# A change to a kernel

A Trainium2 kernel in raw Bass. Each change is traced through the code before it is run; then its result is given, and at the end why.

## The inputs

From the reference program:

~~~python
D_MODEL = 1024
BATCH = 1
SEQ = 512
DEPTH = 2
CHUNK = 64
D_FF = 2816
FFN_RES = 0.5
D_CONV = D_MODEL // 2
CONV_A_WIDTH = 31
N_HEADS_B = 8
HEAD_DIM = 64
D_ATTN = N_HEADS_B * HEAD_DIM
Q_BLOCK = 128
CONV_C_WIDTH = 3
D_SHORT = D_MODEL
N_EVEN = (DEPTH + 1) // 2
N_ODD = DEPTH // 2
D_IN_EVEN = 2 * D_CONV + 3 * D_ATTN + N_HEADS_B
D_IN_ODD = 3 * D_SHORT
EPS = 1e-6
kernel_name = "hybrid_conformer_fox_shortconv_trunk"
_drawn_inputs = setup_inputs
def setup_inputs(seed: int = 0) -> dict:
    key = jax.random.key(seed)
    ks = iter(jax.random.split(key, 32))
    f32 = jnp.float32
    def nrm(shape, fan_in):
        return jax.random.normal(next(ks), shape, f32) * (fan_in ** -0.5)
    def gain(shape):
        return 1.0 + 0.02 * jax.random.normal(next(ks), shape, f32)
    return {
        "x": jax.random.normal(next(ks), (BATCH, SEQ, D_MODEL), f32),
        "ffn1_norm": gain((DEPTH, D_MODEL)),
        "ffn1_w_gate": nrm((DEPTH, D_MODEL, D_FF), D_MODEL),
        "ffn1_w_up": nrm((DEPTH, D_MODEL, D_FF), D_MODEL),
        "ffn1_w_down": nrm((DEPTH, D_FF, D_MODEL), D_FF),
        "mix_norm": gain((DEPTH, D_MODEL)),
        "ffn2_norm": gain((DEPTH, D_MODEL)),
        "ffn2_w_gate": nrm((DEPTH, D_MODEL, D_FF), D_MODEL),
        "ffn2_w_up": nrm((DEPTH, D_MODEL, D_FF), D_MODEL),
        "ffn2_w_down": nrm((DEPTH, D_FF, D_MODEL), D_FF),
        "ev_w_in": nrm((N_EVEN, D_MODEL, D_IN_EVEN), D_MODEL),
        "ev_b_f": jax.random.uniform(next(ks), (N_EVEN, N_HEADS_B), f32, 1.0, 5.0),
        "ev_conv_w": nrm((N_EVEN, CONV_A_WIDTH, D_CONV), CONV_A_WIDTH),
        "ev_conv_b": 0.01 * jax.random.normal(next(ks), (N_EVEN, D_CONV), f32),
        "ev_conv_norm": gain((N_EVEN, D_CONV)),
        "ev_q_norm": gain((N_EVEN, HEAD_DIM)),
        "ev_k_norm": gain((N_EVEN, HEAD_DIM)),
        "ev_w_out": nrm((N_EVEN, D_CONV + D_ATTN, D_MODEL), D_CONV + D_ATTN),
        "od_w_in": nrm((N_ODD, D_MODEL, D_IN_ODD), D_MODEL),
        "od_conv_w": nrm((N_ODD, CONV_C_WIDTH, D_SHORT), CONV_C_WIDTH),
        "od_w_out": nrm((N_ODD, D_SHORT, D_MODEL), D_SHORT),
    }
def setup_inputs(seed=0):
    import zlib
    import numpy as np
    out = dict(_drawn_inputs(seed))
    spreads = {}
    factors = {'ffn1_norm': 3.495,
     'ffn2_norm': 4.824,
     'ev_conv_b': 5.274,
     'ev_conv_norm': 4.657,
     'ev_q_norm': 8.0,
     'ev_k_norm': 8.0}
    for name, (base, spread) in spreads.items():
        noise = np.random.default_rng([zlib.crc32(name.encode()), seed]).standard_normal(out[name].shape)
        drawn = base * np.exp(spread * noise) if base else spread * noise
        out[name] = __import__('jax').numpy.asarray(drawn.astype(out[name].dtype))
    for name, factor in factors.items():
        out[name] = (out[name] * factor).astype(out[name].dtype)
    return out
~~~

## The kernel

This version passes the check below. Parts that the changes do not touch are left out, as marked.

~~~python
import math
from contextlib import ExitStack
import concourse.bass as bass
from concourse import mybir
P = 128
# ... lines 6 to 11 stand in the diff
        self.groups = units // 4
        self.norm = more.get("norm")
        self.next_norm = more.get("next_norm")
        self.gate = more.get("gate")
        self.source = more.get("source")
        self.weights = more.get("weights")
        self.factor = more.get("factor", 1.0)
        self.next = None
def plan(phases):
    unit = pair = gate_act = h = 0
    for n, ph in enumerate(phases):
        ph.unit0, ph.pair0, ph.act0, ph.h0, ph.pair_end = unit, pair, gate_act, h, pair
# ... lines 24 to 28 left out
            if ph.gate == "silu":
                h += ph.units // 2
        if n:
# ... lines 32 to 38 stand in the diff
    FF = t_in["ffn1_w_gate"].shape[2]
    CONV = t_in["ev_conv_w"].shape[2]
    TAPS = t_in["ev_conv_w"].shape[1]
    TAPS_C = t_in["od_conv_w"].shape[1]
    HEADS = t_in["ev_b_f"].shape[1]
    HD = t_in["ev_q_norm"].shape[1]
    ATT = HEADS * HD
    KD, KF, TB = D // P, FF // P, S // P
    CB, AB = CONV // P, ATT // P
    HALF = KF // 2
    QK = 2 * AB
# ... lines 50 to 58 left out
    phases = plan(
# ... lines 60 to 73 left out
    base = -(-nc.sbuf_base // 64) * 64
    end = [base]
    def room(nbytes):
        at = end[0]
        end[0] += -(-nbytes // 32) * 32
        return at
    def at(name, shape, dt, offset):
        return nc.alloc_sbuf_tensor_at(name, shape, dt, offset=offset)
    def own(name, shape, dt=f32):
        return at(name, shape, dt, room(4 * math.prod(shape[1:])))
    ROW = 4 * S
# ... lines 85 to 89 left out
    h_hi, h_lo = at("h_hi", [P, KF, S], f32r, H), at("h_lo", [P, KF, S], f32r, H + KF * ROW)
    raw = own("raw", [P, 4, SLOT])
    w_hi, w_lo = own("w_hi", [P, 2, SLOT], f32r), own("w_lo", [P, 2, SLOT], f32r)
    rstd = own("rstd", [P, S])
    GATE, ACTED, SCALED, HID = room(2 * ROW), room(2 * ROW), room(ROW), room(ROW)
    gate = at("gate", [P, 2, S], f32, GATE)
# ... lines 96 to 107 stand in the diff
    V_CB, V_CN, V_OD = GAINS, GAINS + CB, GAINS + 2 * CB
    V_Q = V_OD + TAPS_C * KD
    NVEC = V_Q + 2
    vec = own("vec", [P, NVEC])
    conv_w = own("conv_w", [P, TAPS * CB])
    qk_gain = own("qk_gain", [P, 2])
# ... lines 114 to 128 left out
    VAT = H + 4 * AB * ROW
    v = at("v", [P, TB, ATT], f32, VAT)
    wf_hi, wf_lo = at("wf_hi", [P, KD, P], f32r, VAT), at("wf_lo", [P, KD, P], f32r, VAT + KD * P * 4)
    CAT = VAT + 2 * TB * ATT * 4
    cat_hi, cat_lo = at("cat_hi", [P, KD, S], f32r, CAT), at("cat_lo", [P, KD, S], f32r, CAT + KD * ROW)
    conv = at("conv", [P, CB, S], f32, CAT)
    qk_raw = at("qk_raw", [P, QK, S], f32, CAT + KD * ROW)
    AIN = CAT + 2 * KD * ROW
    a_in = at("a_in", [P, CB, S], f32, AIN)
# ... lines 138 to 143 left out
    NORM_AT = H + (AB + 2) * ROW
    h_rough = at("h_rough", [2 * HEADS, S], f32, NORM_AT)
    h_mean, h_log = (at(name, [2 * HEADS, S], f32, H + (2 * AB + 2 + n) * ROW)
                      for n, name in enumerate(("h_mean", "h_log")))
    head_rstd = [at(f"head_rstd{n}", [2 * HEADS, S], f32, H + (4 * AB - 2 + n) * ROW)
                 for n in range(2)]
# ... lines 150 to 161 stand in the diff
    pt = [[at(f"pt{par}{c}", [P, HALF_ROWS[c], WIDE], f32, PT[par] + c * TB * WIDE * 4)
           for c in range(2)] for par in range(2)]
    NPR = 8
    PROBS_B = PT[1] + sum(HALF_ROWS) * WIDE * 4
    assert PROBS_B + NPR // 2 * ROW <= XG + 2 * KD * ROW
    probs_a, probs_b = (at(name, [P, NPR // 2, S], f32, off)
                        for name, off in (("probs_a", CAT + KD * ROW), ("probs_b", PROBS_B)))
    y_hi, y_lo = at("y_hi", [P, KD, S], f32r, H), at("y_lo", [P, KD, S], f32r, H + KD * ROW)
    c_in = at("c_in", [P, KD, S], f32, H + 2 * KD * ROW)
    c_out = at("c_out", [P, KD, S], f32, H + 3 * KD * ROW)
    fin = at("fin", [P, 2, S], f32, XG)
    out_rows = at("out_rows", [P, 2, TB, P], f32, XG + 2 * ROW)
    assert end[0] <= nc.sbuf_top, (end[0], nc.sbuf_top)
    DVE_TILES, ACT_TILES = [0, 2], [1, 3]
# ... lines 176 to 188 stand in the diff
    INV_AT, TURN_AT, PT_AT, PV_AT, OUT_AT = 1, 2, 3, 5, 8
    STEPS = TB * (AB - 1) + OUT_AT + 1
    LAST_IN_BANK = 7
# ... lines 192 to 201 left out
    A_SQ, A_SUM = [4, 5, 7, 13], PAIRS
# ... lines 203 to 207 left out
    def raws(ap):
        return ap.bitcast(f32)
    with ExitStack() as ctx:
        bank = [ctx.enter_context(nc.psum_tensor(f"bank{i}", [P, S], f32)) for i in range(BANKS)]
        def sem(name):
            return ctx.enter_context(nc.semaphore(name))
        x_arrived = [sem(f"x_arrived{i}") for i in range(4)]
        first_arrived, first_turned, first_ready = sem("first_arrived"), sem("first_turned"), sem("first_ready")
        tap_made, tap_added = sem("tap_made"), sem("tap_added")
        vec_arrived, conv_arrived, wf_arrived = sem("vec_arrived"), sem("conv_arrived"), sem("wf_arrived")
        w_arrived = [sem(f"w_arrived{i}") for i in range(4)]
        consts_ready, sel_ready, vec_turned, vec_ready = (
            sem("consts_ready"), sem("sel_ready"), sem("vec_turned"), sem("vec_ready"))
        qgain_ready, mask_cleared, identr_ready = (
            sem("qgain_ready"), sem("mask_cleared"), sem("identr_ready"))
        whi_ready, wlo_ready, unit_done = sem("whi_ready"), sem("wlo_ready"), sem("unit_done")
# ... lines 224 to 229 stand in the diff
        gate_scaled, gate_acted, gate_ready, pair_out = (
            sem("gate_scaled"), sem("gate_acted"), sem("gate_ready"), sem("pair_out"))
        hhi_ready, hlo_ready = sem("hhi_ready"), sem("hlo_ready")
# ... lines 233 to 242 left out
        radd_step = sem("radd_step")
        fan_ready, rsel_ready, rsel_step = sem("fan_ready"), sem("rsel_ready"), sem("rsel_step")
# ... lines 245 to 249 left out
        scores_done, max_ready, exp_done = sem("scores_done"), sem("max_ready"), sem("exp_done")
        probs_turned, pt_ready, pv_done = sem("probs_turned"), sem("pt_ready"), sem("pv_done")
        ohi_ready, olo_ready = sem("ohi_ready"), sem("olo_ready")
        conv_done, a_sq, a_added, a_sum = sem("conv_done"), sem("a_sq"), sem("a_added"), sem("a_sum")
# ... lines 254 to 265 left out
        def unit_view(ph, tensor, slot, at_=0):
# ... lines 267 to 273 left out
        def _(sp):
            def load(ph, g, u):
                if isinstance(ph.weights, tuple) and ph.kind == "pair":
                    gw, gc, uw, uc = ph.weights
                    src, c0 = (gw, gc) if u % 2 == 0 else (uw, uc)
                    rows = src.rearrange("(k p) n -> p k n", p=P)
                    src = rows[:, :, bass.ds(c0 + (g * 2 + u // 2) * P, P)]
                elif ph.kind == "resid" and ph.row_tiles == HALF:
                    rows = ph.weights.rearrange("(k p) n -> p k n", p=P)
# ... lines 283 to 290 left out
                else:
                    ww, c0 = ph.weights if isinstance(ph.weights, tuple) else (ph.weights, 0)
# ... lines 293 to 300 left out
            def load_vectors():
# ... lines 302 to 320 left out
                for r in range(0, P, P // 4):
                    sp.dma_start(b_f[r:r + HEADS, :], t_in["ev_b_f"].rearrange("o h -> h o")).then_inc(wf_arrived, 16)
# ... lines 323 to 344 left out
        def _(pool):
            pool.memset(ident[:, :], 0.0).then_inc(consts_ready, 1)
            pool.memset(ones[:, :], 1.0).then_inc(consts_ready, 1)
            pool.memset(sq_sum[:, :], 0.0).then_inc(sq_cleared, 1)
# ... lines 349 to 355 left out
            pool.affine_select(out=ident[:, :], in_=ident[:, :], compare_op=ALU.not_equal, fill=1.0, base=0,
                               pattern=[[-1, P]], channel_multiplier=1).then_inc(consts_ready, 1)
            pool.memset(head_sel[:, :, :], 0.0).then_inc(sel_ready, 1)
            pool.wait_ge(sel_ready, 1)
            for t in range(QK):
                for half in range(2):
# ... lines 362 to 371 stand in the diff
                    pool.memset(sq_sum[:, :], 0.0).then_inc(sq_cleared, 1)
                pool.wait_ge(sq_cleared, norm + 1)
                with pool.Fori(0, KD // 2) as g:
                    for half in range(2):
                        pool.wait_ge(sq_ready, g * 2 + (KD * norm + half + 1))
# ... lines 377 to 382 stand in the diff
                    b, shift = ACT_TILES[m // TAPS], m % TAPS
                    if shift == 0:
                        continue
                    p = m - m // TAPS - 1
# ... lines 387 to 395 stand in the diff
                def one(f, par):
                    src = gate if ph.gate == "none" else acted
                    if ph.gate == "none":
                        pool.wait_ge(gate_scaled, f + (ph.pair0 + 1))
                    else:
                        pool.wait_ge(gate_acted, f + (ph.act0 + 1))
                    if not isinstance(f, int) or ph.pair0 + f > 0:
                        pool.wait_ge(pair_out, f + ph.pair0)
                    pool.tensor_tensor(scaled[:, :], src[:, par, :], rstd[:, :], ALU.mult).then_inc(gate_ready, 1)
                one(0, 0)
                one(1, 1)
                if ph is A_GATE:
                    for f in range(2, n):
                        one(f, f % 2)
                        add_taps(ACT_TAPS_A[2 * f - 4])
                        add_taps(ACT_TAPS_A[2 * f - 3])
                else:
                    with pool.Fori(1, n // 2) as g:
                        for par in range(2):
                            one(g * 2 + par, par)
# ... lines 416 to 421 stand in the diff
                    pool.memset(raws(wf_lo[:, :, :]), 0.0).then_inc(wf_cleared, 1)
                if ph.kind == "pair":
                    gates(ph)
                if ph.kind == "single":
                    with pool.Fori(0, KD) as f:
                        pool.wait_ge(conv3_done, f + 1)
                        tile = c_out[:, bass.ds(f, 1), :]
                        pool.tensor_tensor(tile, tile, rstd[:, :].unsqueeze(1), ALU.mult).then_inc(y_gated, 1)
                if ph is A_GATE:
                    pool.wait_ge(pair_out, ph.pair0 + CB)
# ... lines 432 to 434 left out
                    for n in range(2):
                        for half in range(2):
                            view = head_fan[n][:, half::2, :].rearrange("r j (a c) -> r j a c", a=2)
                            pool.affine_select(out=view, in_=view, compare_op=ALU.not_equal, fill=1.0,
                                               base=-2 * (half * AB + n * AB // 2),
# ... lines 440 to 464 stand in the diff
                            i = 2 * (t - INV_AT) + 1
                            n = (tile_of(i)[1] + 1) * P
                            pool.wait_ge(inv_ready, t - INV_AT + 1)
# ... lines 468 to 480 stand in the diff
                if ph.kind in ("resid", "out") and ph.next_norm is not None:
                    if ph is A_OUT:
# ... lines 483 to 485 left out
        def _(act):
            act.dma_start(first_rows[:, :], t_in["ffn1_norm"].rearrange("l (k p) -> (l k) p", p=P))\
                .then_inc(first_arrived, 16)
            def split_hi(ph, g, u):
                if u >= 4 and isinstance(g, int) and g == ph.groups - 1:
                    ph, g, u = ph.next, 0, u - 4
                    if ph is None:
                        return
                n = ph.row_tiles * P
                i = ph.unit0 + u if not isinstance(g, int) else ph.unit0 + u + 4 * g
                if isinstance(g, int):
                    act.wait_ge(w_arrived[u % 4], 16 * (i // 4 + 1))
                    if ph.kind == "out" and i - ph.unit0 >= 2:
                        act.wait_ge(unit_done, i - 3)
                    elif i >= 2:
                        act.wait_ge(unit_done, i - 1)
                else:
                    act.wait_ge(w_arrived[u % 4], g * 16 + 16 * (i // 4 + 1))
                    act.wait_ge(unit_done, g * 4 + (i - 1))
                c0 = split_place(ph, u)
# ... lines 506 to 511 stand in the diff
                act.activation(xg_hi[:, one, :], x[:, one, :], ACT.Copy, scale=vec[:, bass.ds(j + GAIN_COL[norm], 1)])\
                    .then_inc(xhi_ready, 1)
                act.activation(sq[:, half:half + 1, :], x[:, one, :], ACT.Square).then_inc(sq_ready, 1)
# ... lines 515 to 521 left out
            def head_root(n):
                norm_root(qk_mean, n, h_mean[:, :], h_log[:, :], h_rough[:, :], head_rough)
                act.wait_ge(head_rough, n)
                act.activation(bank[4 + n][0:2 * HEADS, :], h_rough[:, :], ACT.Square).then_inc(qk_root, 1)
            def pair(ph):
                def group(g):
                    first = isinstance(g, int) and g == 0
                    for u in range(4):
                        f, par = g * 2 + u // 2, u // 2
                        if not (first and u in (1, 2)):
                            split_hi(ph, g, u + 2)
                        if first and u == 1:
                            split_hi(ph, g, 4)
                        if ph is A_GATE and first and u == 3:
                            act.wait_ge(wf_arrived, 16 * 5)
                            act.wait_ge(wf_cleared, 2)
# ... lines 538 to 545 stand in the diff
                            if not first:
                                act.wait_ge(gate_ready, f + (ph.pair0 - 1))
                            act.activation(acted[:, par, :], gate[:, par, :], func).then_inc(gate_acted, 1)
                        if ph is A_GATE and not first:
                            conv_taps(ACT_TAPS_A[u])
                        if u % 2 == 1 and ph.gate == "silu":
                            act.wait_ge(pair_out, f + (ph.pair0 + 1))
                            act.activation(h_hi[:, bass.ds(f, 1), :], hid[:, :], ACT.Copy).then_inc(hhi_ready, 1)
# ... lines 554 to 590 left out
            def send(j, par):
# ... lines 592 to 599 left out
                act.activation(out_rows[:, par, :, :], bank[6 + par][:, :].rearrange("p (t c) -> p t c", t=TB),
                               ACT.Copy).then_inc(out_staged, 1)
# ... lines 602 to 605 left out
            def conv_taps(n):
                for m in range(act_taps[0], min(act_taps[0] + n, TAPS * len(ACT_TILES))):
                    b, shift = ACT_TILES[m // TAPS], m % TAPS
                    k = TAPS - 1 - shift
                    wk = conv_w[:, k * CB + b:k * CB + b + 1]
                    if shift == 0:
                        act.wait_ge(pair_out, A_GATE.pair0 + b + 1)
                        act.activation(conv[:, b, :], a_in[:, b, :], ACT.Identity, scale=wk,
# ... lines 614 to 622 stand in the diff
                t = HEAD_ORDER[n]
                dst = q_hi if t < AB else k_hi
# ... lines 625 to 634 stand in the diff
                               scale=vec[:, V_CN + b:V_CN + b + 1]).then_inc(a_acted, 1)
                act.wait_ge(a_acted, b + 1)
                act.activation(cat_hi[:, b, :], a_act[b][:, :], ACT.Copy).then_inc(ahi_ready, 1)
            def attention(ph):
                for t in range(STEPS):
# ... lines 640 to 646 left out
                    if j is not None:
                        act.wait_ge(pv_done, 2 * j + 2)
                        act.activation(cat_hi[:, CB + j, :], bank[6 + j % 2][:, :], ACT.Copy).then_inc(ohi_ready, 1)
                    if 0 <= t - PT_AT < PAIRS:
                        for i in (2 * (t - PT_AT), 2 * (t - PT_AT) + 1):
                            qb, par, chunk = tile_of(i)[1], i % 2, i // 4
# ... lines 653 to 655 left out
                            c0 = qb % 2 * P
                            act.activation(pt[par][chunk % 2][:, 0:qb + 1, c0:c0 + P],
                                           bank[4 + par][:, 0:(qb + 1) * P].rearrange("p (k q) -> p k q", q=P),
                                           ACT.Copy).then_inc(pt_ready, 1)
                    if t < PAIRS:
                        for i in (2 * t, 2 * t + 1):
                            n = (tile_of(i)[1] + 1) * P
                            act.wait_ge(max_ready, i + 1)
                            if i >= NPR:
# ... lines 665 to 685 stand in the diff
            new_x(1, 1, 0)
            with act.Fori(1, KD // 2) as g:
                for half in range(2):
                    new_x(g * 2 + half, half, 0)
            split_hi(phases[0], 0, 1)
            for ph in phases:
# ... lines 692 to 695 left out
                elif ph.kind == "out":
                    merge(ph)
                elif ph.kind == "single":
                    for i in range(ph.units):
                        split_hi(ph, i // 4, i % 4 + 2)
# ... lines 701 to 706 stand in the diff
                    act.activation(qk_gain[:, 1:2], vec[:, V_Q + 1:V_Q + 2], ACT.Copy).then_inc(qgain_ready, 1)
                    for i in range(ph.units):
                        split_hi(ph, i // 4, i % 4 + 2)
                        act.wait_ge(qk_out, i + 1)
                        if i >= 4:
# ... lines 712 to 717 stand in the diff
                            act.activation(lf[3][:, :], lf[2][:, :], ACT.Ln, bias=1.0).then_inc(lf_log, 1)
                        if i == CUM_AT:
                            act.wait_ge(cum_ready, 1)
                            act.wait_ge(gate_ready, A_GATE.pair0 + CB)
                            act.activation(cum_r[:, :], cum[:, :], ACT.Copy).then_inc(cumhi_ready, 1)
# ... lines 723 to 748 left out
        def _(dve):
# ... lines 750 to 761 left out
            def split_lo(ph, g, u):
# ... lines 763 to 768 left out
                c0 = split_place(ph, u)
                dve.tensor_tensor(w_lo[:, u % 2, c0:c0 + n], raw[:, u % 4, 0:n], raws(w_hi[:, u % 2, c0:c0 + n]),
                                  ALU.subtract).then_inc(wlo_ready, 1)
            def xg_low(j, norm):
                dve.wait_ge(xhi_ready, j + (KD * norm + 1))
                one = bass.ds(j, 1)
                dve.scalar_tensor_tensor(xg_lo[:, one, :], x[:, one, :], vec[:, bass.ds(j + GAIN_COL[norm], 1)],
                                         raws(xg_hi[:, one, :]), ALU.mult, ALU.subtract).then_inc(xlo_ready, 1)
# ... lines 777 to 782 left out
            def conv_taps(n, late=False):
                for b, shift in tap_order[taps[0]:taps[0] + n]:
                    k = TAPS - 1 - shift
                    wk = conv_w[:, k * CB + b:k * CB + b + 1]
                    src = a_in[:, b, :] if late else bank[7][:, :]
                    if shift == 0:
                        if b == DVE_TILES[0]:
                            dve.wait_ge(pair_out, A_GATE.pair0 + b + 1)
                        else:
                            dve.wait_ge(conv_done, 1)
                            dve.tensor_copy(bank[7][:, :], a_in[:, b, :]).then_inc(conv_moved, 1)
                            dve.wait_ge(conv_moved, 1)
                        op = dve.tensor_scalar(conv[:, b, :], src, wk, vec[:, V_CB + b:V_CB + b + 1],
                                               ALU.mult, ALU.add)
                    else:
                        dve.wait_ge(step, tap_step[b])
                        op = dve.scalar_tensor_tensor(conv[:, b, shift:S], src[:, 0:S - shift], wk,
                                                      conv[:, b, shift:S], ALU.mult, ALU.add)
                    if k == 0:
                        op.then_inc(conv_done, 1)
                    else:
                        links[0] += 1
                        op.then_inc(step, 1)
                        tap_step[b] = links[0]
                taps[0] += n
            def pair(ph):
                def group(g):
                    first = isinstance(g, int) and g == 0
                    for u in range(4):
                        f, half = g * 2 + u // 2, u // 2
                        if ph is A_GATE and not first and u == 0:
                            dve.wait_ge(wfhi_ready, 1)
                            dve.tensor_tensor(gate_cols(wf_lo),
                                              wf_raw[:, :, :].unsqueeze(2).broadcast_to([P, KD, 4, HEADS]),
                                              raws(gate_cols(wf_hi)), ALU.subtract).then_inc(wflo_ready, 1)
# ... lines 818 to 821 left out
                        if first and u == 3 and ph is phases[0]:
                            dve.wait_ge(vec_turned, 2)
                            dve.tensor_copy(vec[:, FIRST:NVEC], bank[7][:, 0:NVEC - FIRST]).then_inc(vec_ready, 1)
                            dve.tensor_copy(conv_w[:, :], bank[7][:, P:P + TAPS * CB]).then_inc(vec_ready, 1)
# ... lines 826 to 847 left out
                        elif ph.gate == "sigmoid":
                            dst = bank[7][:, :] if f == DVE_TILES[0] else a_in[:, f, :]
# ... lines 850 to 1005 left out
            for j in range(KD + 1):
# ... lines 1007 to 1011 left out
                if j:
# ... lines 1013 to 1015 left out
                    dve.scalar_tensor_tensor(xg_lo[:, j - 1, :], bank[TURN_BANKS[(j - 1) % len(TURN_BANKS)]][:, :],
                                             vec[:, j - 1 + GAIN_COL[0]:j + GAIN_COL[0]], raws(xg_hi[:, j - 1, :]),
                                             ALU.mult, ALU.subtract).then_inc(xlo_ready, 1)
            split_lo(phases[0], 0, 1)
            for ph in phases:
# ... lines 1021 to 1026 left out
                elif ph.kind == "single":
                    for i in range(ph.units):
# ... lines 1029 to 1033 left out
                        dve.tensor_tensor(hid[:, :], bank[i % 4][:, :], c_out[:, i, :], ALU.mult).then_inc(y_out, 1)
# ... lines 1035 to 1037 left out
                elif ph.kind == "qk":
# ... lines 1039 to 1041 left out
                    for i in range(ph.units):
                        dve.wait_ge(unit_done, ph.unit0 + i + 1)
                        dve.tensor_tensor(qk_raw[:, i, :], bank[i % 4][:, :], rstd[:, :], ALU.mult).then_inc(qk_out, 1)
# ... lines 1045 to 1062 left out
                        if i == QK - 1:
                            dve.wait_ge(lorow_step, 3)
                            dve.wait_ge(cumhi_ready, 1)
                            dve.scalar_tensor_tensor(cum_r[:, :], cum[:, :], lo_row[:, 0:1], raws(cum_r[:, :]),
                                                     ALU.mult, ALU.subtract).then_inc(cumlo_ready, 1)
# ... lines 1068 to 1071 left out
        def _(pe):
# ... lines 1073 to 1085 left out
            def projection(ph, g, u, wait_x=False, before=None):
# ... lines 1087 to 1089 left out
                for k in range(KD):
                    if before:
                        before(k)
                    if wait_x:
                        pe.wait_ge(xlo_ready, KD * ph.norm + k + 1)
# ... lines 1095 to 1097 left out
            def pair(ph):
                def group(g):
                    first = isinstance(g, int) and g == 0
                    for u in range(4):
                        if not first:
                            pe.wait_ge((gate_scaled, pair_out)[u % 2], g * 2 + (ph.pair0 + u // 2 - 1))
# ... lines 1104 to 1106 left out
                        projection(ph, g, u, wait_x=first and u == 0, before=hook)
# ... lines 1108 to 1113 left out
                        if first and u == 1 and ph is phases[0]:
                            pe.wait_ge(first_ready, 1)
                            pe.wait_ge(vec_arrived, 16 * 9)
                            pe.transpose(bank[7][:, 0:NVEC - FIRST], vec_rows[:, :],
                                         ident[0:NVEC - FIRST, 0:NVEC - FIRST]).then_inc(vec_turned, 1)
# ... lines 1119 to 1130 stand in the diff
            def turn_x(j):
                n = len(TURN_BANKS)
                if j >= n:
# ... lines 1134 to 1147 left out
            def resid(ph):
# ... lines 1149 to 1151 left out
                def group(g):
                    first = isinstance(g, int) and g == 0
                    for u in range(4):
# ... lines 1155 to 1159 left out
                        for k in range(ph.row_tiles):
                            kk = part * ph.row_tiles + k
                            if first and j == 0:
                                if ph.source == "h":
                                    pe.wait_ge(hlo_ready, phases[phases.index(ph) - 1].h0 + kk + 1)
# ... lines 1165 to 1197 left out
            def merge(ph):
                for g in range(ph.groups):
                    for u in range(4):
                        pe.wait_ge(wlo_ready, 4 * g + ph.unit0 + u + 1)
                        merge_part(ph, g, u, [CB - 1] if g == 0 else list(range(CB)))
            def attention():
# ... lines 1204 to 1211 stand in the diff
                        pe.wait_ge(v_even, t)
                        pe.wait_ge(v_odd, t)
                    else:
# ... lines 1215 to 1217 left out
                    both = [(2 * j + par, slice(par * HD, (par + 1) * HD), bank[score_bank(2 * t + par)]) for par in range(2)]
                    for h, rows, dst in both:
                        pe.matmul(dst[:, 0:n], q_hi[rows, j, qs], k_hi[rows, j, 0:n], start=True, stop=False)
                    for h, rows, dst in both:
                        pe.matmul(dst[:, 0:n], q_hi[rows, j, qs], k_lo[rows, j, 0:n], start=False, stop=False)
# ... lines 1223 to 1236 stand in the diff
                        if i >= 2:
                            pe.wait_ge(pt_ready, i - 1)
                        n = tile_of(i)[1] + 1
# ... lines 1240 to 1258 left out
                for t in range(STEPS):
                    if t < PAIRS:
                        scores(t)
                    if t == A_SUM:
                        pe.wait_ge(exp_done, 2 * t - 2)
                        pe.wait_ge(a_added, CB - 1)
                        pe.matmul(bank[3][:, :], ones[:, :], sq_sum[:, :], start=True, stop=True).then_inc(a_sum, 1)
# ... lines 1266 to 1296 left out
            pe.transpose(bank[7][:, 0:FIRST], first_rows[:, :], ident[0:FIRST, 0:FIRST]).then_inc(first_turned, 1)
            for ph in phases:
# ... lines 1299 to 1304 left out
                elif ph.kind == "single":
                    for i in range(ph.units):
                        if i >= 4:
                            pe.wait_ge(y_out, i - 3)
                        else:
                            pe.wait_ge((gate_scaled, pair_out)[i % 2], ph.pair_end - 1 + i // 2)
                        projection(ph, i // 4, i % 4)
                elif ph.kind == "qk":
                    pe.wait_ge(rstd_ready, 2)
                    for tb in range(TB):
# ... lines 1315 to 1321 stand in the diff
                        else:
                            pe.wait_ge((gate_scaled, pair_out)[i % 2], A_GATE.pair0 + CB - 1 + i // 2)
# ... lines 1324 to 1329 left out
                elif ph.kind == "v":
                    for u in range(ph.units):
                        pe.wait_ge(wlo_ready, ph.unit0 + u + 1)
                        wh, wl = weights(ph, u)
                        for tb in range(TB):
                            if u == 0:
                                pe.wait_ge(qk_out, QK - TB + tb + 1)
# ... lines 1337 to 1350 left out
                    pe.wait_ge(rsel_ready, 2)
# ... lines 1352 to 1355 left out
def kernel(**inputs):
# ... lines 1357 to 1361 left out
    for name in _INS:
        a = np.ascontiguousarray(inputs[name])
        arrays[f"in_{name}"] = a
        t_in[name] = nc.dram_tensor(f"in_{name}", a.shape, mybir.dt.from_np(a.dtype), kind="ExternalInput").ap()
# ... lines 1366 to 1368 left out
~~~

## The check

Each version is built for the chip and then run in the instruction-level simulator with its race detector on. The run must end, and the outputs must be finite and agree with the reference within bounds. A version can fail by a data race, a semaphore race, a deadlock, NaN or inf, wrong values, a read of memory that it has not written, or a refusal by the build. The simulator fills memory that was never written with NaN and refuses most reads of bytes that still belong to an earlier tile.

## Change 1, to the kernel above

~~~diff
--- before.py
+++ after.py
@@ -6,6 +6,7 @@
 BANKS = 8
 EPS = 1e-6
 MASKED = -1.0e30
+LOG_EXP = "natural_log_exp_and_others"
 class Phase:
     def __init__(self, kind, units, row_tiles, **more):
         self.kind, self.units, self.row_tiles = kind, units, row_tiles
@@ -32,7 +33,7 @@
             phases[n - 1].next = ph
     return phases
 def trunk(nc, t_in, out):
-    f32, f32r = mybir.dt.float32, mybir.dt.float32r
+    f32, f32r, bf16 = mybir.dt.float32, mybir.dt.float32r, mybir.dt.bfloat16
     ACT, ALU, AX = mybir.ActivationFunctionType, mybir.AluOpType, mybir.AxisListType
     x_in = t_in["x"]
     _, S, D = x_in.shape
@@ -96,12 +97,14 @@
     acted = at("acted", [P, 2, S], f32, ACTED)
     scaled = at("scaled", [P, S], f32, SCALED)
     hid = at("hid", [P, S], f32, HID)
-    sq = own("sq", [P, 2, S])
+    SQ = room(2 * ROW)
+    sq, sum_hi, sum_lo = at("sq", [P, 2, S], f32, SQ), at("sum_hi", [P, S], f32r, SQ), at("sum_lo", [P, S], f32r, SQ + ROW)
     sq_sum = own("sq_sum", [P, S])
     cum = own("cum", [P, S])
     WIDE = 2 * P
-    ident, ones = own("ident", [P, P]), own("ones", [P, P])
-    ident_r, mask_r = own("ident_r", [P, P], f32r), own("mask_r", [P, P + WIDE], f32r)
+    ident, ones, ones_r = own("ident", [P, P]), own("ones", [P, P]), own("ones_r", [P, P], f32r)
+    mask = own("mask", [P, P])
+    ident_b, mask_b = at("ident_b", [P, P], bf16, room(2 * P)), at("mask_b", [P, P], bf16, room(2 * P))
     GAINS = 6 * KD
     GAIN_COL = [(n % 3 * 2 + n // 3) * KD for n in range(6)]
     FIRST = 2 * KD
@@ -150,12 +153,12 @@
     head_fan = [at(f"head_fan{n}", [2 * HEADS, AB, P], f32, off) for n, off in enumerate((VAT + 2 * KD * P * 4, AIN))]
     qk_nrm = at("qk_nrm", [P, 2, S], f32, ACTED)
     lf = [at(f"lf{i}", [P, S], f32, H + (AB + i) * ROW) for i in range(4)]
-    NPROD = 4
-    tap_prod = at("tap_prod", [P, NPROD, S], f32, CAT + CB * ROW)
+    tap_prod = [at(f"tap_prod{n}", [P, S], f32, off)
+                for n, off in enumerate([CAT + (CB + n) * ROW for n in range(4)] + [GATE, GATE + ROW, HID])]
     qk_sq_at = [sq[:, 0, :], sq[:, 1, :]] + [
         at(f"qk_sq{n}", [P, S], f32, VAT + 2 * KD * P * 4 + (2 + n) * ROW)[:, :] for n in range(2)]
-    row_sel = at("row_sel", [P, HEADS, P], f32r, GATE)
-    row_add = at("row_add", [P, HEADS, P // 2], f32r, HID)
+    SPAN = 16
+    row_sel, row_add = own("row_sel", [P, HEADS, SPAN], f32r), own("row_add", [P, HEADS, SPAN], f32r)
     cum_r = at("cum_r", [P, S], f32r, SCALED)
     HALF_ROWS = [TB, TB // 2]
     PT = [XG + sum(HALF_ROWS) * WIDE * 4 * par for par in range(2)]
@@ -176,13 +179,21 @@
     TAPS_A, TAPS_QK = [0, 4, 3, 4, 4, 4, 4, 4], [2, 2, 3, 2, 4, 1, 4, 1]
     assert sum(TAPS_A) + sum(TAPS_QK[:2]) == TAPS
     TAPS_V, TAPS_T = [2, 2, 2], 1
-    ACT_TAPS_A, ACT_TAPS_QK, ACT_TAPS_V = [3, 3, 4, 3], [0, 4, 4, 4, 4, 4, 5, 5], [2, 3, 2, 3, 3, 2]
+    ACT_TAPS_A, ACT_TAPS_QK, ACT_TAPS_V = [3, 3, 4, 3], [0, 4, 4, 4, 4, 4, 5, 5], [2, 3, 3, 3, 4, 4]
     ACT_TAPS_T = {t: 1 for t in range(1, 5)}
-    assert sum(ACT_TAPS_A + ACT_TAPS_QK + ACT_TAPS_V) + sum(ACT_TAPS_T.values()) == TAPS * len(ACT_TILES)
+    assert sum(ACT_TAPS_A + ACT_TAPS_QK + ACT_TAPS_V) == TAPS * len(ACT_TILES)
+    EARLY = sum(ACT_TAPS_A) - sum(ACT_TAPS_A) // TAPS - 1
+    PROD_HOME, PROD_PAST = [], []
+    for n in range(len(ACT_TILES) * (TAPS - 1)):
+        homes = range(4 if n < EARLY else len(tap_prod))
+        past = {h: max([m for m in range(n) if PROD_HOME[m] == h], default=-1) for h in homes}
+        PROD_HOME.append(min(homes, key=lambda h: past[h]))
+        PROD_PAST.append(past[PROD_HOME[n]])
     HEAD_ORDER = [half * AB + j for j in range(AB) for half in range(2)]
     CUM_AT = 6
     V_FANS = [(0, 2), (1, 0), (2, 0), (2, 2), (3, 0), (3, 1)]
     Q_ORDER = [TB - 1, TB - 2, 1, 0]
+    SPLIT_NORM = 2
     TILES = HEADS * TB
     PAIRS = TILES // 2
     CHUNKS = PAIRS // 2
@@ -224,6 +235,7 @@
         x_turned = sem("x_turned")
         x_new, xhi_ready, xlo_ready = sem("x_new"), sem("xhi_ready"), sem("xlo_ready")
         sq_ready, sq_added, sq_cleared = sem("sq_ready"), sem("sq_added"), sem("sq_cleared")
+        sumhi_ready, sumlo_ready, onesr_ready = sem("sumhi_ready"), sem("sumlo_ready"), sem("onesr_ready")
         log_ready = sem("log_ready")
         ssq_done, mean_ready, root_ready, rstd_ready = (
             sem("ssq_done"), sem("mean_ready"), sem("root_ready"), sem("rstd_ready"))
@@ -362,10 +374,11 @@
                     pool.memset(head_sel[half * HD:(half + 1) * HD, t, 2 * t + half:2 * t + half + 1], 1.0)\
                         .then_inc(sel_ready, 1)
             pool.wait_ge(sel_ready, 1 + 2 * QK)
-            pool.memset(raws(mask_r[:, :]), 0.0).then_inc(mask_cleared, 1)
+            pool.memset(mask[:, :], 0.0).then_inc(mask_cleared, 1)
             pool.wait_ge(mask_cleared, 1)
-            pool.affine_select(out=mask_r[:, P:2 * P], in_=raws(mask_r[:, P:2 * P]), compare_op=ALU.is_ge,
+            pool.affine_select(out=mask[:, :], in_=mask[:, :], compare_op=ALU.is_ge,
                                fill=MASKED, base=0, pattern=[[-1, P]], channel_multiplier=1).then_inc(sel_ready, 1)
+            pool.memset(raws(ones_r[:, :]), 1.0).then_inc(onesr_ready, 1)
             def add_squares(norm):
                 if norm:
                     pool.wait_ge(ssq_done, norm)
@@ -377,6 +390,11 @@
                         pool.tensor_tensor(sq_sum[:, :], sq_sum[:, :], sq[:, half, :], ALU.add)\
                             .then_inc(sq_added, 1)
                         pool.wait_ge(sq_added, g * 2 + (KD * norm + half + 1))
+                if norm < SPLIT_NORM:
+                    return
+                pool.tensor_copy(sum_hi[:, :], sq_sum[:, :]).then_inc(sumhi_ready, 1)
+                pool.wait_ge(sumhi_ready, norm - SPLIT_NORM + 1)
+                pool.tensor_tensor(sum_lo[:, :], sq_sum[:, :], raws(sum_hi[:, :]), ALU.subtract).then_inc(sumlo_ready, 1)
             pool_taps = [0]
             def add_taps(n):
                 for m in range(pool_taps[0], min(pool_taps[0] + n, TAPS * len(ACT_TILES))):
@@ -387,9 +405,22 @@
                     pool.wait_ge(tap_made, m + 1)
                     if p:
                         pool.wait_ge(tap_added, p)
-                    pool.tensor_tensor(conv[:, b, shift:S], conv[:, b, shift:S], tap_prod[:, p % NPROD, 0:S - shift],
+                    pool.tensor_tensor(conv[:, b, shift:S], conv[:, b, shift:S], tap_prod[PROD_HOME[p]][:, 0:S - shift],
                                        ALU.add).then_inc(tap_added, 1)
                 pool_taps[0] += n
+            def norm_squares(n):
+                b = (0, 1, 3, 2)[n]
+                if b in DVE_TILES:
+                    pool.wait_ge(conv_done, DVE_TILES.index(b) + 1)
+                else:
+                    pool.wait_ge(tap_added, (TAPS - 1) * (ACT_TILES.index(b) + 1))
+                if n >= 2:
+                    pool.wait_ge(a_added, n - 1)
+                pool.tensor_tensor(sq[:, n % 2, :], conv[:, b, :], conv[:, b, :], ALU.mult).then_inc(a_sq, 1)
+                if n:
+                    pool.wait_ge(a_sq, n + 1)
+                    first = sq[:, 0, :] if n == 1 else sq_sum[:, :]
+                    pool.tensor_tensor(sq_sum[:, :], first, sq[:, n % 2, :], ALU.add).then_inc(a_added, 1)
             def gates(ph):
                 pool.wait_ge(rstd_ready, ph.norm + 1)
                 n = ph.units // 2
@@ -416,6 +447,18 @@
             for ph in phases:
                 if ph.norm == 0 and ph.kind == "pair":
                     add_squares(0)
+                    pool.memset(raws(row_sel[:, :, :]), 0.0).then_inc(rsel_step, 1)
+                    pool.memset(raws(row_add[:, :, :]), 0.0).then_inc(radd_step, 1)
+                    for n, off in enumerate(range(0, P, 32)):
+                        sign = 1.0 if n % 2 == 0 else -1.0
+                        pool.wait_ge(rsel_step, n + 1)
+                        pool.affine_select(out=row_sel[:, :, :], in_=raws(row_sel[:, :, :]), compare_op=ALU.not_equal,
+                                           fill=sign, base=-off, pattern=[[-1, HEADS], [0, SPAN]],
+                                           channel_multiplier=1).then_inc(rsel_ready if n == 3 else rsel_step, 1)
+                        pool.wait_ge(radd_step, n + 1)
+                        pool.affine_select(out=row_add[:, :, :], in_=raws(row_add[:, :, :]), compare_op=ALU.not_equal,
+                                           fill=-sign, base=-off, pattern=[[-1, HEADS], [0, SPAN]],
+                                           channel_multiplier=1).then_inc(rsel_ready if n == 3 else radd_step, 1)
                 if ph is A_GATE:
                     pool.wait_ge(unit_done, ph.unit0)
                     pool.memset(raws(wf_hi[:, :, :]), 0.0).then_inc(wf_cleared, 1)
@@ -440,25 +483,10 @@
                                                pattern=[[-2, AB // 2], [-1, 2], [0, HD]], channel_multiplier=1)\
                                 .then_inc(fan_ready, 1)
                     pool.wait_ge(fan_ready, 6)
-                    pool.wait_ge(rstd_ready, 2)
-                    pool.wait_ge(gate_acted, ph.act0 + CB)
-                    pool.wait_ge(pair_out, ph.pair0 + CB)
-                    pool.memset(raws(row_sel[:, :, :]), 0.0).then_inc(rsel_step, 1)
-                    pool.memset(raws(row_add[:, :, :]), 0.0).then_inc(radd_step, 1)
-                    for n, off in enumerate(range(0, P, 32)):
-                        sign = 1.0 if n % 2 == 0 else -1.0
-                        pool.wait_ge(rsel_step, n + 1)
-                        pool.affine_select(out=row_sel[:, :, :], in_=raws(row_sel[:, :, :]), compare_op=ALU.not_equal,
-                                           fill=sign, base=-off, pattern=[[-1, HEADS], [0, P]],
-                                           channel_multiplier=1).then_inc(rsel_ready if n == 3 else rsel_step, 1)
-                        pool.wait_ge(radd_step, n + 1)
-                        pool.affine_select(out=row_add[:, :, :], in_=raws(row_add[:, :, :]), compare_op=ALU.not_equal,
-                                           fill=-sign, base=-off, pattern=[[-1, HEADS], [0, P // 2]],
-                                           channel_multiplier=1).then_inc(rsel_ready if n == 3 else radd_step, 1)
                     for n in range(QK):
                         add_taps(ACT_TAPS_QK[n])
                 if ph is VP:
-                    add_taps(sum(ACT_TAPS_V))
+                    add_taps(sum(ACT_TAPS_V) - sum(ACT_TAPS_T.values()))
                     pool.wait_ge(ssq_done, 2)
                     for t in range(STEPS):
                         if 0 <= t - INV_AT < PAIRS:
@@ -468,13 +496,8 @@
                             pool.tensor_scalar(probs(i, n), probs(i, n), row_inv[:, i:i + 1], None, ALU.mult)\
                                 .then_inc(probs_odd, 1)
                         add_taps(ACT_TAPS_T.get(t, 0))
-                        if t in A_SQ[1:]:
-                            b = A_SQ.index(t)
-                            pool.wait_ge(a_sq, b + 1)
-                            if b > 1:
-                                pool.wait_ge(a_added, b - 1)
-                            first = sq[:, 0, :] if b == 1 else sq_sum[:, :]
-                            pool.tensor_tensor(sq_sum[:, :], first, sq[:, b % 2, :], ALU.add).then_inc(a_added, 1)
+                        if t in A_SQ:
+                            norm_squares(A_SQ.index(t))
                     pool.wait_ge(a_rstd, 1)
                     for b in range(CB):
                         pool.tensor_tensor(conv[:, b, :], conv[:, b, :], rstd[:, :], ALU.mult).then_inc(a_scaled, 1)
@@ -506,6 +529,8 @@
                 act.activation(w_hi[:, u % 2, c0:c0 + n], raw[:, u % 4, 0:n], ACT.Copy).then_inc(whi_ready, 1)
             def new_x(j, half, norm):
                 act.wait_ge(x_new, j + (KD * norm + 1))
+                if norm > SPLIT_NORM and isinstance(j, int) and j == 0:
+                    act.wait_ge(ssq_done, norm)
                 if not isinstance(j, int) or KD * norm + j >= 2:
                     act.wait_ge(sq_added, j + (KD * norm - 1))
                 one = bass.ds(j, 1)
@@ -538,8 +563,12 @@
                             act.activation(gate_cols(wf_hi), wf_raw[:, :, :].unsqueeze(2).broadcast_to([P, KD, 4, HEADS]),
                                            ACT.Copy).then_inc(wfhi_ready, 1)
                         if first and u == 0:
+                            if ph.norm >= SPLIT_NORM:
+                                split_hi(ph, g, 3)
+                            act.preload_act_table_set(LOG_EXP)
                             norm_root(mean_ready, ph.norm + 1, mean_sq[:, :], log_mean[:, :], rough[:, :], root_ready)
-                            split_hi(ph, g, 3)
+                            if ph.norm < SPLIT_NORM:
+                                split_hi(ph, g, 3)
                         if u % 2 == 0 and ph.gate != "none":
                             func = ACT.Silu if ph.gate == "silu" else ACT.Sigmoid
                             act.wait_ge(gate_scaled, f + (ph.pair0 + 1))
@@ -614,9 +643,9 @@
                                        bias=vec[:, V_CB + b:V_CB + b + 1]).then_inc(tap_made, 1)
                         continue
                     p = m - m // TAPS - 1
-                    if p >= NPROD:
-                        act.wait_ge(tap_added, p - NPROD + 1)
-                    act.activation(tap_prod[:, p % NPROD, 0:S - shift], a_in[:, b, 0:S - shift], ACT.Copy,
+                    if PROD_PAST[p] >= 0:
+                        act.wait_ge(tap_added, PROD_PAST[p] + 1)
+                    act.activation(tap_prod[PROD_HOME[p]][:, 0:S - shift], a_in[:, b, 0:S - shift], ACT.Copy,
                                    scale=wk).then_inc(tap_made, 1)
                 act_taps[0] += n
             def qk_high(n):
@@ -625,10 +654,6 @@
                 act.wait_ge(qk_scaled, n + 1)
                 act.activation(dst[:, t % AB, :], qk_nrm[:, n % 2, :], ACT.Copy,
                                scale=qk_gain[:, t // AB:t // AB + 1]).then_inc(qkhi_ready, 1)
-            def norm_squares(b, n):
-                if n >= 2:
-                    act.wait_ge(a_added, n - 1)
-                act.activation(sq[:, n % 2, :], conv[:, b, :], ACT.Square).then_inc(a_sq, 1)
             def conv_silu(b):
                 act.wait_ge(a_scaled, b + 1)
                 act.activation(a_act[b][:, :], conv[:, b, :], ACT.Silu,
@@ -665,21 +690,10 @@
                                 act.wait_ge(probs_turned, i - NPR + 1)
                             act.activation(probs(i, n), bank[score_bank(i)][:, 0:n], ACT.Exp, bias=neg_max[:, i:i + 1],
                                            accum_out=row_sum[:, i:i + 1]).then_inc(exp_done, 1)
-                    conv_taps(ACT_TAPS_T.get(t, 0))
-                    if t in A_SQ:
-                        n = A_SQ.index(t)
-                        if n < 2:
-                            act.wait_ge(conv_done, 1)
-                            act.wait_ge(tap_added, (TAPS - 1) * n)
-                        elif n == 2:
-                            act.wait_ge(tap_added, (TAPS - 1) * 2)
-                        else:
-                            act.wait_ge(conv_done, 2)
-                        norm_squares((0, 1, 3, 2)[n], n)
                     if t == A_ROOT:
                         norm_root(am_ready, 1, a_mean[:, :], a_log[:, :], a_rough[:, :], ar_ready)
             act.wait_ge(consts_ready, 3)
-            act.activation(ident_r[:, :], ident[:, :], ACT.Copy).then_inc(identr_ready, 1)
+            act.activation(ident_b[:, :], ident[:, :], ACT.Copy).then_inc(identr_ready, 1)
             act.wait_ge(first_ready, 1)
             new_x(0, 0, 0)
             split_hi(phases[0], 0, 0)
@@ -701,6 +715,8 @@
                         act.wait_ge(y_out, i + 1)
                         act.activation(y_hi[:, i, :], hid[:, :], ACT.Copy).then_inc(yhi_ready, 1)
                 elif ph.kind == "qk":
+                    act.wait_ge(sel_ready, 2 + 2 * QK)
+                    act.activation(mask_b[:, :], mask[:, :], ACT.Copy).then_inc(identr_ready, 1)
                     act.wait_ge(vec_ready, 2)
                     act.activation(qk_gain[:, 0:1], vec[:, V_Q:V_Q + 1], ACT.Copy, scale=1.0 / math.sqrt(HD))\
                         .then_inc(qgain_ready, 1)
@@ -712,6 +728,7 @@
                             act.wait_ge(qk_sum, i - 3)
                         act.activation(qk_sq_at[i % 4], qk_raw[:, i, :], ACT.Square).then_inc(qk_sq, 1)
                         if i == 1:
+                            act.preload_act_table_set(LOG_EXP)
                             act.wait_ge(lf_abs, 1)
                             act.activation(lf[2][:, :], lf[1][:, :], ACT.Exp, scale=-1.0).then_inc(lf_exp, 1)
                             act.wait_ge(lf_exp, 1)
@@ -1119,12 +1136,18 @@
                             pe.wait_ge(conv_arrived, 16)
                             pe.transpose(bank[7][:, P:P + TAPS * CB], conv_rows[:, :],
                                          ident[0:TAPS * CB, 0:TAPS * CB]).then_inc(vec_turned, 1)
-                        if first and u == 0 and ph is not phases[0]:
+                        if first and u == (1 if ph.norm >= SPLIT_NORM else 0) and ph is not phases[0]:
                             sum_squares(ph)
                 run_groups(ph, group)
             def sum_squares(ph):
-                pe.wait_ge(sq_added, KD * (ph.norm + 1))
-                pe.matmul(bank[6][:, :], ones[:, :], sq_sum[:, :], start=True, stop=True).then_inc(ssq_done, 1)
+                if ph.norm < SPLIT_NORM:
+                    pe.wait_ge(sq_added, KD * (ph.norm + 1))
+                    pe.matmul(bank[6][:, :], ones[:, :], sq_sum[:, :], start=True, stop=True).then_inc(ssq_done, 1)
+                    return
+                pe.wait_ge(onesr_ready, 1)
+                pe.wait_ge(sumlo_ready, ph.norm - SPLIT_NORM + 1)
+                pe.matmul(bank[6][:, :], ones_r[:, :], sum_hi[:, :], start=True, stop=False)
+                pe.matmul(bank[6][:, :], ones_r[:, :], sum_lo[:, :], start=False, stop=True).then_inc(ssq_done, 1)
             def late_squares(k):
                 if k == 2:
                     sum_squares(phases[0])
@@ -1204,8 +1227,7 @@
                 def scores(t):
                     qb = Q_ORDER[t % TB]
                     n, j = max((qb + 1) * P, WIDE), t // TB
-                    qs, c0 = slice(qb * P, (qb + 1) * P), max(qb - 1, 0) * P
-                    m0 = (qb - c0 // P) * P
+                    qs = slice(qb * P, (qb + 1) * P)
                     if t == 0:
                         pe.wait_ge(qk_scaled, QK)
                     elif t <= 2:
@@ -1223,14 +1245,15 @@
                     for h, rows, dst in both:
                         pe.matmul(dst[:, 0:n], q_lo[rows, j, qs], k_hi[rows, j, 0:n], start=False, stop=False)
                     for h, rows, dst in both:
-                        pe.matmul(dst[:, 0:n], row_sel[rows, h, :], cum_r[rows, 0:n], start=False, stop=False)
+                        pe.matmul(dst[:, 0:n], row_sel[rows, h, 0:1].broadcast_to([HD, P]),
+                                  cum_r[rows, 0:n], start=False, stop=False)
                     for h, rows, dst in both:
-                        pe.matmul(dst[:, 0:n].rearrange("p (k c) -> p k c", c=P // 2), cum_r[rows, qs],
-                                  row_add[rows, h:h + 1, :].broadcast_to([HD, 2 * n // P, P // 2]),
+                        pe.matmul(dst[:, 0:n].rearrange("p (k c) -> p k c", c=SPAN), cum_r[rows, qs],
+                                  row_add[rows, h:h + 1, :].broadcast_to([HD, n // SPAN, SPAN]),
                                   start=False, stop=False)
                     for h, rows, dst in both:
-                        pe.matmul(dst[:, c0:c0 + WIDE], ident_r[:, :], mask_r[:, P - m0:P - m0 + WIDE],
-                                  start=False, stop=True).then_inc(scores_done, 1)
+                        pe.matmul(dst[:, qs], ident_b[:, :], mask_b[:, :], start=False, stop=True)\
+                            .then_inc(scores_done, 1)
                 def turn(t):
                     for i in (2 * t, 2 * t + 1):
                         pe.wait_ge(probs_odd if i % 2 else probs_even, t + 1)
@@ -1315,7 +1338,7 @@
                         last = pe.transpose(bank[4][:, tb * P:(tb + 1) * P], rstd[:, tb * P:(tb + 1) * P], ident[:, :])
                     last.then_inc(col_done, 1)
                     pe.wait_ge(sel_ready, 2 + 2 * QK)
-                    pe.wait_ge(identr_ready, 1)
+                    pe.wait_ge(identr_ready, 2)
                     for i in range(ph.units):
                         if i >= 4:
                             pe.wait_ge(qk_out, i - 3)
~~~

### Trace

1. Hunks in diff order.
 - `LOG_EXP` and `bf16` are added.
 - `sum_hi`/`sum_lo` (f32r) alias the two halves of `sq`. `ones_r`, `mask`, `ident_b` and `mask_b` are new; `ident_r` and `mask_r` go.
 - `tap_prod` becomes seven homes: four in CAT, then GATE, GATE+ROW, HID. `row_sel`/`row_add` get their own 16-wide storage.
 - `ACT_TAPS_V` grows, with `PROD_HOME`/`PROD_PAST`. Three semaphores are added.
 - Pool: the mask is built in f32, `ones_r` is memset, the sum is split for norms ≥ 2, `norm_squares` moves in from Act, and the row_sel build moves early.
 - Act: a new `ssq_done` wait, `split_hi(3)` before `norm_root` for norms ≥ 2, two table preloads, `mask_b`, and the attention taps and squares removed.
 - PE: `sum_squares` moves to u=1 for norms ≥ 2 as two f32r matmuls; the score operands change; `identr_ready` goes to 2.

2. Space. Added per partition: `ones_r` 512, `mask` 512, two bf16 tiles 512, row tiles 1024, making 2560. Removed: `ident_r` 512 and `mask_r` 1536, making 2048. Growth is 512 bytes; the full total cannot be formed.

3. Do `sum_hi`/`sum_lo` overwrite squares still needed? Pool's last loop trip waits `sq_added` at KD*norm+8, so both halves are consumed. The copy signals `sumhi_ready`, the subtract waits norm-2+1 (norm 2 gives 1, norm 5 gives 4), and PE waits `sumlo_ready` at the same number. The next writer is Act's Square for norm 3, behind `act.wait_ge(ssq_done, norm)` = 3, reached after norms 0, 1 and 2. Even apart from that line, norm 3's `x_new` follows a residual that depends on the rstd made from that sum. Ordered.

4. Does moving `sum_squares` to u=1 close a cycle? Act at u=0 does `split_hi(2)`, then `split_hi(3)`, which waits `unit_done` at unit0+2. That needs PE projections 0 and 1, whose weights were split beforehand. PE then issues the sum after projection 1, and Act reaches `norm_root`. The first group has no gate wait before u=1. DVE may wait on `ssq_done` in lines left out, but w_lo for unit 1 is already made, so PE can still reach the sum. No cycle.

5. Tap totals. `ACT_TAPS_A` 13, QK 30, V 2+3+3+3+4+4 = 19: 62 = 31*2, as the assert demands. Pool adds 13, 30, 15, then one at each of t=1..4: 62 also.

6. Product homes. EARLY = 13-0-1 = 12, so p=0..11 rotate through CAT homes 0..3. p=12, 13, 14 take homes 4, 5, 6 with past -1; p=15 takes home 0 with past 8, and the cycle is then seven long. For p=59, past is 52, so Act waits `tap_added` ≥ 53. Before entering attention Pool adds through m=57, p=55, giving 56. Act therefore finishes all products in V with no need of Pool's attention iterations. No deadlock.

7. Are GATE and HID free at p=12? That is m=13, in QK after A_GATE. Act itself read `gate` through the sigmoid, after waiting `gate_scaled`. Act also waits `qk_out`, a DVE result later than A_GATE's DVE work and than DVE's use of `hid`. `row_sel` and `row_add`, formerly there, have moved. The next DVE use of `gate` is in FFN2, after Pool's last add has fed `a_sum`. Clear.

8. Do late CAT homes meet `cat_hi`? Pool's additions at t=1..4 are p=56..59 in homes 6, 0, 1, 2. Home 0 is `cat_hi[4]`, first written by Act after `pv_done` 2, which needs Pool's `probs_odd` for t=3. That is issued at iteration 4, after p=58's add waited for p=57. Homes 1 and 2 are overwritten heads later. Ordered.

9. `norm_squares` on Pool. n=0 writes `sq` half 0, formerly read by PE's qk sums. Pool reaches t=4 after `inv_ready` 4, which follows exp, max and scores, later on PE than those sums. n=1 waits `a_sq` 2; n=2 waits `a_added` 1 before rewriting half 0; n=3 waits 2. Tile 3 needs `tap_added` 60, added by t=4 and asked at t=7. Tile 2 needs `conv_done` 2 at t=13. PE's `a_added` wait of 3 is met. These waits also cover the cross-core Pool hazard of which the Trainium skill warns.

10. Score operands. `row_sel[rows, h, 0:1].broadcast_to([HD, P])` repeats one column, where the old tile held identical columns. `row_add` broadcasts [HD, n/16, 16]; at n=512 that is 32 by 16, 512 columns, one bank. The fills keep the same signs and offsets. `rsel_ready` reaches 2 as PE requires, only earlier; the removed waits guarded the old GATE and HID bytes.

11. Mask. The old window put the triangle on the diagonal block and zeros elsewhere, so masking only `dst[:, qs]` is equal in value. For qb=0, columns 128..255 were unmasked before and exp reads only n=128. The old stop also covered only 256 of 512 columns at qb=3. Both bf16 operands match and add into fp32; -1e30 rounds harmlessly. `sel_ready` totals 2+2*QK; Act waits it, writes `mask_b`, and PE waits `identr_ready` 2. Act reaches that without PE's qk units.

12. Is `ones_r`, written only by a memset through `raws`, legal as an f32r operand? Its 1.0 is exact. The old matmul read `mask_r` columns 0..127 and 256..383, which only an f32 memset had written, so those bytes had the same origin. `onesr_ready` guards the read. A per-tensor producer rule would differ here; the Trainium skill does not say.

13. `preload_act_table_set(LOG_EXP)` names a set which the Trainium skill lists with both exp and ln. It writes no named buffer and sits only in static code. Whether the builder takes the call is not shown by the printed lines.

14. Weighing: no printed wait is unmet and no aliasing is open. The riskiest new access is Pool's `sum_hi` over `sq`, closed by the `sq_added` loop wait before it and Act's `ssq_done` wait after. Residual doubt is a build refusal over `ones_r` or the preload. The forecast is a pass.

Verdict before the run: it passes the check (chance of passing: 77 in 100).

### Result

The version passed the check. It also gave the right result on a Trainium2 chip.

## Why change 1 passed

A near version deadlocked:

~~~text
DeadlockException: Deadlock detected!
simulate(): machine quiescent with 14 timeline(s) still parked — deadlock:
  The program has branches, so an instruction said to be still to come may never run.
  Core 0: PE is stuck at I-6749 (EventSemaphore, just before kernel.py:1148): onesr_ready (Sem135) is 0 and must be >= 1. Nothing found on this core adds to it.
  Core 0: ACT is stuck at I-2252 (Activation, kernel.py:543): mean_ready (Sem138) is 2 and must be >= 3. DVE I-3862 (TensorScalarPtr, kernel.py:844) would add 1, but DVE is stuck a
~~~

From that version to this one:

~~~diff
--- before.py
+++ after.py
@@ -379,4 +379,5 @@
             pool.affine_select(out=mask[:, :], in_=mask[:, :], compare_op=ALU.is_ge,
                                fill=MASKED, base=0, pattern=[[-1, P]], channel_multiplier=1).then_inc(sel_ready, 1)
+            pool.memset(raws(ones_r[:, :]), 1.0).then_inc(onesr_ready, 1)
             def add_squares(norm):
                 if norm:
~~~

The new sum for norms 2 to 5 has PE read `ones_r` in two f32r matmuls, behind `pe.wait_ge(onesr_ready, 1)`. The only printed line that writes those bytes and raises that semaphore is Pool's `pool.memset(raws(ones_r[:, :]), 1.0).then_inc(onesr_ready, 1)`. It stands in Pool's straight setup code, after the `mask` select and before any `add_squares` call. One increment therefore comes well before norm 2, and it serves every later norm because the wait asks only for 1.

The near version lacks just that line. Its message says PE is stuck with `onesr_ready` at 0 and that nothing found on the core adds to it. ACT is stuck with `mean_ready` at 2, needing 3. That fits the code: norms 0 and 1 return from `sum_squares` before the new wait, while `norm_root(mean_ready, ph.norm + 1, ...)` asks for 3 at norm 2. DVE would supply that mean; the message is cut off at its own stall, which is likely the missing sum.

The rule comes from the code and the message: a wait needs an increment that is issued on some engine. The aliasing of `sum_hi` over `sq` holds through the `sq_added` wait before the copy and `act.wait_ge(ssq_done, norm)` after it.

The trace in hindsight. Step 12 decided it: it named the memset as the writer of `ones_r` and `onesr_ready` as the guard, though it put its weight on f32r legality and did not count the increment against the wait.

Recounted: 512 bytes of growth, 62 taps, EARLY 12, home 0 for p=15, `tap_added` 53 for p=59, homes 6, 0, 1, 2 for p=56 to 59.

Step 4's "w_lo for unit 1 is already made", step 7's next DVE use of `gate` and step 8's link from `pv_done` to Pool's `probs_odd` rest on left-out lines. The pass settles for this build the doubts over the preload call and over a memset-only f32r operand.

To carry over. When a change adds a constant tile with its own ready semaphore, find the line or lines that increment the semaphore once the tile is written, and check that they do not stand behind the first wait, directly or through other engines' waits, even if that wait comes only at a later norm.
